# A change to a kernel

A Trainium2 kernel in raw Bass. Each change is traced through the code before it is run; then its result is given, and at the end why.

## The inputs

From the reference program:

~~~python
D_MODEL = 2048
BATCH = 1
SEQ = 256
DEPTH = 1
CHUNK = 64
EPS = 1e-6
ATTN_HEADS = 16
ATTN_KV_HEADS = 2
ATTN_HEAD_DIM = 64
ATTN_GROUP = ATTN_HEADS // ATTN_KV_HEADS
ATTN_WIDTH = ATTN_HEADS * ATTN_HEAD_DIM
ATTN_KV_WIDTH = ATTN_KV_HEADS * ATTN_HEAD_DIM
WINDOW = 128
WINDOW_CHUNKS = WINDOW // CHUNK
HG_WIDTH = D_MODEL - ATTN_WIDTH
HG_EXPAND = 128
HG_HEADS = HG_WIDTH // HG_EXPAND
HG_KEY_DIM = HG_EXPAND
HG_VAL_DIM = HG_WIDTH // HG_HEADS
HG_KEY_WIDTH = HG_HEADS * HG_KEY_DIM
D_MIX = ATTN_WIDTH + HG_WIDTH
D_FF = 5632
CONV_WIDTH = 3
SPLIT_SIZES = (ATTN_WIDTH, ATTN_KV_WIDTH, ATTN_KV_WIDTH, HG_KEY_WIDTH, HG_KEY_WIDTH, HG_WIDTH, HG_WIDTH)
SPLIT_POINTS = tuple(int(s) for s in np.cumsum(SPLIT_SIZES)[:-1])
D_IN_PROJ = int(sum(SPLIT_SIZES))
kernel_name = "hybrid_swa_hgrn2_convffn"
_drawn_inputs = setup_inputs
def setup_inputs(seed: int = 0) -> dict:
    key = jax.random.key(seed)
    ks = jax.random.split(key, 16)
    nrm = jax.random.normal
    return {
        "x": nrm(ks[0], (BATCH, SEQ, D_MODEL), jnp.float32),
        "attn_norm": 1.0 + 0.02 * nrm(ks[1], (DEPTH, D_MODEL), jnp.float32),
        "w_in": nrm(ks[2], (DEPTH, D_MODEL, D_IN_PROJ), jnp.float32) * D_MODEL ** -0.5,
        "q_norm": 1.0 + 0.02 * nrm(ks[3], (DEPTH, ATTN_HEAD_DIM), jnp.float32),
        "k_norm": 1.0 + 0.02 * nrm(ks[4], (DEPTH, ATTN_HEAD_DIM), jnp.float32),
        "attn_sinks": 0.5 * nrm(ks[5], (DEPTH, ATTN_HEADS), jnp.float32),
        "hg_lb_logits": 0.5 * nrm(ks[6], (DEPTH + 1, HG_KEY_WIDTH), jnp.float32),
        "hg_norm": 1.0 + 0.02 * nrm(ks[7], (DEPTH, HG_VAL_DIM), jnp.float32),
        "w_out": nrm(ks[8], (DEPTH, D_MIX, D_MODEL), jnp.float32) * D_MIX ** -0.5,
        "ffn_norm": 1.0 + 0.02 * nrm(ks[9], (DEPTH, D_MODEL), jnp.float32),
        "w_ffn_up": nrm(ks[10], (DEPTH, D_MODEL, 2 * D_FF), jnp.float32) * D_MODEL ** -0.5,
        "ffn_conv_w": nrm(ks[11], (DEPTH, CONV_WIDTH, 2 * D_FF), jnp.float32) * CONV_WIDTH ** -0.5,
        "ffn_conv_b": 0.01 * nrm(ks[12], (DEPTH, 2 * D_FF), jnp.float32),
        "w_ffn_down": nrm(ks[13], (DEPTH, D_FF, D_MODEL), jnp.float32) * D_FF ** -0.5,
    }
def setup_inputs(seed=0):
    import zlib
    import numpy as np
    out = dict(_drawn_inputs(seed))
    spreads = {}
    factors = {'attn_norm': 3.967,
     'q_norm': 8.0,
     'k_norm': 8.0,
     'attn_sinks': 8.0,
     'hg_norm': 6.236,
     'ffn_norm': 11.593,
     'ffn_conv_b': 24.499}
    for name, (base, spread) in spreads.items():
        noise = np.random.default_rng([zlib.crc32(name.encode()), seed]).standard_normal(out[name].shape)
        drawn = base * np.exp(spread * noise) if base else spread * noise
        out[name] = __import__('jax').numpy.asarray(drawn.astype(out[name].dtype))
    for name, factor in factors.items():
        out[name] = (out[name] * factor).astype(out[name].dtype)
    return out
~~~

## The kernel

This version passes the check below. Parts that the changes do not touch are left out, as marked.

~~~python
import concourse.bass as bass
from concourse import mybir
from contextlib import ExitStack
F32 = mybir.dt.float32
F32R = mybir.dt.float32r
I32 = mybir.dt.int32
ACT = mybir.ActivationFunctionType
ALU = mybir.AluOpType
AX = mybir.AxisListType.X
P = 128
D_MODEL, SEQ, CHUNK = 2048, 256, 64
EPS = 1e-6
HEADS, KV_HEADS, HEAD_DIM = 16, 2, 64
HG_HEADS, HG_DIM = 8, 128
D_FF, CONV = 5632, 3
KT = D_MODEL // P
KT_FF = D_FF // P
TT = SEQ // P
RING = 4
HALF_UNIT = 512
FREE = 1
BANK_PAIRS = 2
GC = 256
GT = 512
Q_GROUPS = HEADS * HEAD_DIM // GC
PAIRS = HG_HEADS // 2
COL_Q, COL_KV = 0, HEADS * HEAD_DIM
COL_HQ = COL_KV + 2 * KV_HEADS * HEAD_DIM
COL_HF = COL_HQ + HG_HEADS * HG_DIM
COL_HI = COL_HF + HG_HEADS * HG_DIM
COL_HG = COL_HI + HG_HEADS * HG_DIM
BLOCK = 4
LEVELS = [4, 8, 16, 32, 64]
MASKED_LEVELS = LEVELS[:-1]
NARROW = 32
NL = len(LEVELS)
HALF = P // 2
UP_GROUPS = D_FF // GC
UP_PAIRS = D_FF // GT
OUT_GROUPS = D_MODEL // GT
COLUMN_TILES = [slice(0, HALF), slice(HALF, P)]
NARROW_TILES = [slice(k, k + NARROW) for k in range(0, P, NARROW)]
CHUNKS = KT // 4
Q_F0 = 1 + Q_GROUPS
QUADS_OUT = KT // 8
Q_OUT = Q_F0 + 4 * PAIRS
Q_UP = Q_OUT + QUADS_OUT * OUT_GROUPS
# ... lines 48 to 62 stand in the diff
              for at in range(QUADRUPLES)] for pair in range(COLUMN_PAIRS)]
ADDED_BEHIND = (23, "a")
MERGE_BEHIND = [(22, "a"), (43, "b")]
OLD_RING = 4
SLOTS = 4
SMALL_SLOT = SLOTS - 1
def slots_in_turn():
    slot_of, turn = [None] * OLD_RING, 0
    for kind in KINDS[OLD_RING:]:
        if kind in "CD":
            slot_of.append(SMALL_SLOT)
        else:
            slot_of.append(turn % SMALL_SLOT)
            turn += 1
# ... lines 77 to 84 stand in the diff
G_DOWN = G_UP + 2 * UP_GROUPS
KEYS = 2 * P
PENALTIES = 12
FAR = -1e34
ROW = P * 4
EXP_MAX = 2.0 ** 62
FORGET_MIN = 2.0 ** -63
def hybrid_layer(nc, x, attn_norm, w_in, q_norm, k_norm, sinks, lb_logits, hg_norm, w_out,
                 ffn_norm, w_up, conv_w, conv_b, w_down, out):
    ctx = ExitStack()
    with ctx:
        def sb(name, shape, dt=F32):
            return ctx.enter_context(nc.sbuf_tensor(name, shape, dt))
        def sem(name):
            return ctx.enter_context(nc.semaphore(name))
        def align_next(name):
            start = nc.sbuf_base + -nc.sbuf_base % 32
            if start % ROW:
                sb(name, [P, (-start % ROW) // 4])
        align_next("ahead_of_tiles")
        more_start = nc.sbuf_base
        sb("more_sums", [P, 14 * 256])
        xt = sb("xt", [P, TT, D_MODEL])
        xt_region = [nc.sbuf_base - TT * D_MODEL * 4, nc.sbuf_base]
        hs = sb("hs", [P, KT, 2 * SEQ], F32R)
        hs_region = [nc.sbuf_base - KT * 2 * SEQ * 4, nc.sbuf_base]
        raw = sb("raw", [P, RING, 1024])
        w_hi = sb("w_hi", [P, RING, 1024], F32R)
        w_lo = sb("w_lo", [P, RING, 1024], F32R)
# ... lines 114 to 134 stand in the diff
        LB = 2 * KT
        Q_GAIN = LB + 2 * HG_HEADS
        K_GAIN = Q_GAIN + 1
        HG_GAIN = Q_GAIN + 2
        C_BIAS = N_SMALL
        def conv_col(tap):
            return N_SMALL + (1 + tap) * N_CONV
        def region(name, size):
            align_next("ahead_of_" + name)
            sb(name, [P, size // 4])
            return [nc.sbuf_base - size, nc.sbuf_base]
        def sb_at(place, name, shape, dt=F32):
            size = 4
            for n in shape[1:]:
                size *= n
            start = place[0]
            place[0] += size
            place[0] += -place[0] % ROW
            assert place[0] <= place[1], name
            return nc.alloc_sbuf_tensor_at(name, shape, dt, offset=start)
        early = region("early_region", 18 * ROW)
        place = list(early)
        ident = sb_at(place, "ident", [P, P])
# ... lines 158 to 164 stand in the diff
        tile_start = sb_at(place, "tile_start", [P, 2 * SEQ])
        dist = sb_at(place, "dist", [P, KEYS])
        place = list(small)
        U = sb_at(place, "U", [P, 2, SEQ + 2])
        C = sb_at(place, "C", [P, 3, 2, SEQ])
        large = region("large_region", KT_FF * 2 * SEQ * 4)
        place = list(large)
        mix = sb_at(place, "mix", [P, KT, 2 * SEQ], F32R)
        FE = sb_at(place, "FE", [P, 2, SEQ])
        setup_place = list(place)
        QE = sb_at(place, "QE", [P, 2, SEQ])
        GE = sb_at(place, "GE", [P, TT, GC])
        OG = sb_at(place, "OG", [P, TT, 2, P])
        V = sb_at(place, "V", [P, TT, 2 * P])
        SG = sb_at(place, "SG", [P, 2 * SEQ])
        SQ = sb_at(place, "SQ", [P, 2 * SEQ])
        RS = sb_at(place, "RS", [P, 2 * SEQ])
        ST = sb_at(place, "ST", [P, 2, 3, P])
        shared = list(place)
        K = sb_at(place, "K", [P, 2, SEQ])
        LF = sb_at(place, "LF", [P, 2 * SEQ])
        B = sb_at(place, "B", [P, 2 * SEQ])
        XK = sb_at(place, "XK", [P, NL, 2 * SEQ])
        QB = sb_at(place, "QB", [P, 2 * SEQ])
        KB = sb_at(place, "KB", [P, 2 * SEQ])
        twice_centre = sb_at(place, "twice_centre", [P, 2 * SEQ // BLOCK])
        ahead_of_e = list(place)
        E = sb_at(place, "E", [P, NL + 1, 2, 2 * SEQ // 2])
        penalty = sb_at(ahead_of_e, "penalty", [P, PENALTIES, KEYS])
        place = list(setup_place)
        apart = sb_at(place, "apart", [P, KEYS])
        place = [large[0] + KT // 2 * 2 * SEQ * 4, large[0] + KT * 2 * SEQ * 4]
        kz = sb_at(place, "kz", [P, KV_HEADS * 2, SEQ])
        vt = sb_at(place, "vt", [P, 3, P])
        QN = sb_at(place, "QN", [P, 2, SEQ])
        PR = sb_at(place, "PR", [P, 4, KEYS])
        top = sb_at(place, "top", [P, 4, TT])
        place = list(setup_place)
        PT = sb_at(place, "PT", [P, 2, 2, 2, 2, P])
        exp_sink = sb("exp_sink", [P, 2, TT, 4])
        den = sb("den", [P, 2, TT, 4])
        place = list(shared)
        squares = sb_at(place, "squares", [P, TT, D_MODEL])
        place = list(large)
        gated = sb_at(place, "gated", [P, KT_FF, 2 * SEQ], F32R)
        place = list(early)
        s_tiles = [(sb_at(place, f"s_hi{n}", [P, 3, P], F32R), sb_at(place, f"s_lo{n}", [P, 3, P], F32R))
                   for n in range(3)]
        place = [more_start, xt_region[1]]
        s_tiles += [(sb_at(place, f"s_hi{n}", [P, 3, P], F32R), sb_at(place, f"s_lo{n}", [P, 3, P], F32R))
                    for n in range(3, RESIDENT_SUMS - 1)]
        s_tiles.append((sb("s_hi_top", [P, 3, P], F32R), sb("s_lo_top", [P, 3, P], F32R)))
        at_the_end = gated[:, KT_FF - 2:KT_FF, 0:3 * P]
        s_tiles += [[at_the_end[:, n, :].rearrange("p (c m) -> p c m", m=P) for n in range(2)]] * PARKED_SUMS
        parked_sums = sb_at(list(small), "parked_sums", [P, PARKED_SUMS, 2, 3, P], F32R)
        sums_in_dram = nc.dram_tensor("s_parked", (P, PARKED_SUMS * 2 * 3 * P), F32)
        sums_in_dram_v = sums_in_dram.ap().rearrange("p (s n m) -> p s n m", n=2, m=3 * P)
        x2 = sb_at(list(small), "x2", [P, TT, 2 * GT])
# ... lines 223 to 234 left out
        bank = [ctx.enter_context(nc.psum_tensor(f"bank{i}", [P, 512], F32)) for i in range(8)]
        loaded = [sem(f"loaded{i}") for i in range(RING)]
        units_hi = sem("units_hi")
        units_split = sem("units_split")
# ... lines 239 to 285 left out
        silu_a, ab_made, gated_hi, gated_lo = (
            sem("silu_a"), sem("ab_made"), sem("gated_hi"), sem("gated_lo"))
# ... lines 288 to 315 left out
        bank_rows = bank[5]
# ... lines 317 to 339 left out
        def is_seven(pair, at):
            return PATTERNS[pair][at] == "S"
        def seven_of(pair, at):
            return pair * SEVENS + SEVEN_AT[pair].index(at)
        def third_sum_in_dram(q):
            pair, at = divmod(q, QUADRUPLES)
            return is_seven(pair, at) and K_PAIR_AT[pair][at] in THIRD_SUM_IN_DRAM
        def third_sums_loaded(q):
            n = sum(third_sum_in_dram(m) and SLOT_OF[m] == SLOT_OF[q] for m in range(OLD_RING, q + 1))
# ... lines 349 to 353 left out
        def last_piece_in(q, piece, same_place, blocks):
            last = []
            for n in range(*blocks(q, piece).indices(7)):
                users = [piece_number(m, p) for m in range(OLD_RING, q) if same_place(m) for p in pieces_of(m)
                         if n in range(*blocks(m, p).indices(7))]
                if users:
                    last.append(users[-1])
            return max(last) if last else None
        def raw_piece_before(q, piece):
            return last_piece_in(q, piece, lambda m: SLOT_OF[m] == SLOT_OF[q], raw_blocks_of)
        def hi_piece_before(q, piece):
            return last_piece_in(q, piece, lambda m: m % HI_SLOTS == q % HI_SLOTS, blocks_of)
        LAST_OLD = piece_number(OLD_RING - 1, "b")
        def blocks_of(q, piece):
            if is_seven(*divmod(q, QUADRUPLES)):
                return {"a": slice(0, 2), "b": slice(2, 5), "c": slice(5, 7)}[piece]
            if KINDS[q] in "Dd":
                return {"a": slice(3, 5), "b": slice(5, 7)}[piece]
            return {"a": slice(0, 2), "b": slice(5, 7)}[piece]
        def raw_blocks_of(q, piece):
            if SLOT_OF[q] == SMALL_SLOT:
                return {"a": slice(0, 2), "b": slice(2, 4)}[piece]
            return blocks_of(q, piece)
        def slot_of(q, piece, as_lo):
            if SLOT_OF[q] == SMALL_SLOT:
                return slot3["ab".index(piece)][as_lo][:, :, :]
            return slots[SLOT_OF[q]][as_lo][:, blocks_of(q, piece), :]
        def raw_of(q, piece):
            return slot_of(q, piece, 0)
        def lo_slot(q, piece):
            return slot_of(q, piece, 1)
        def hi_slot(q, piece):
            return hi_slots[q % HI_SLOTS][:, blocks_of(q, piece), :]
        def in_large_slot(q):
            return KINDS[q] in "cd"
        def loaded_of(q, piece):
            return (four_loaded if in_large_slot(q) else down_loaded)[piece][SLOT_OF[q]]
        def down_loads(q):
            n = sum(is_seven(*divmod(m, QUADRUPLES)) + 1 for m in range(OLD_RING, q + 1)
                    if SLOT_OF[m] == SLOT_OF[q] and in_large_slot(m) == in_large_slot(q))
            return 16 * n
        def wait_for_down(engine, q, piece):
            engine.wait_ge(loaded_of(q, piece), down_loads(q))
        def wait_until_used(engine, number):
            engine.wait_ge(units_used, number + 1 + RING)
        sums_of = [[bank[2], bank[3], bank[6], bank[7]], [bank[0], bank[1], bank[4], bank[5]]]
        def bank_c(pair, t, b):
            return sums_of[pair][2 * t + b]
        def bank_p1(pair):
            return sums_of[1 - pair][0]
        def bank_q5(pair):
            return sums_of[1 - pair][1]
        def bank_p6(pair):
            return sums_of[1 - pair][2]
        def bank_p7(pair):
            return sums_of[1 - pair][3]
        def out_columns(pair, b):
            return slice((2 * pair + b) * GT, (2 * pair + b + 1) * GT)
        def out_both(pair):
            return slice(2 * pair * GT, 2 * (pair + 1) * GT)
# ... lines 414 to 420 stand in the diff
        AS_MERGED = [(1, 0), (0, 0), (0, 1), (1, 1)]
        LAST_BANKS = [(b, t) for b in range(2) for t in range(TT)]
        def halves(ap, width):
            v = ap.rearrange("p (n two w) -> p n two w", two=2, w=width)
            return v[:, :, 0, :], v[:, :, 1, :]
        block = ctx.enter_context(nc.Block())
        @block.sync
        def _(sp):
            def load_unit(quad, i, view, row, rows_n, col, cols_n):
                sp.wait_ge(units_split, quad * RING + i + 1)
                sp.dma_start(raw[:, i, :].rearrange("p (k n) -> p k n", k=rows_n),
                             view[:, row:row + rows_n, bass.ds(col, cols_n)]).then_inc(loaded[i], 16)
            def load_channels(quad, view, col):
                for i in range(RING):
                    load_unit(quad, i, view, 4 * i, 4, col, GC)
            for t in range(TT):
                sp.dma_start(xt[:, t, :], x_v[:, t, :]).then_inc(x_loaded[t], 16)
            for half, loads in enumerate((half_loaded, loaded[0])):
                sp.dma_start(raw[:, 0, half * HALF_UNIT:(half + 1) * HALF_UNIT].rearrange("p (k n) -> p k n", k=2),
                             w_in_v[:, 2 * half:2 * half + 2, COL_KV:COL_KV + GC]).then_inc(loads, 16)
            for i in range(1, RING):
                load_unit(0, i, w_in_v, 4 * i, 4, COL_KV, GC)
            sp.dma_start(rows[LB:LB + 2 * HG_HEADS, 0, :], lb_logits.rearrange("l (h c) -> (l h) c", c=P))\
                .then_inc(small_loaded, 16)
            for i in range(2):
                c = slice(i * HEAD_DIM, (i + 1) * HEAD_DIM)
                sp.dma_start(rows[Q_GAIN:Q_GAIN + 1, 0, c], q_norm).then_inc(small_loaded, 16)
                sp.dma_start(rows[K_GAIN:K_GAIN + 1, 0, c], k_norm).then_inc(small_loaded, 16)
            sp.dma_start(rows[HG_GAIN:HG_GAIN + 1, 0, :], hg_norm).then_inc(small_loaded, 16)
            sp.dma_start(rows[0:N_CONV, 1, :], conv_b.rearrange("a (r c) -> (a r) c", c=P))\
                .then_inc(conv_loaded, 16)
            for tap in range(CONV):
                sp.dma_start(rows[0:N_CONV, 2 + tap, :],
                             conv_w[tap:tap + 1, :].rearrange("a (r c) -> (a r) c", c=P))\
                    .then_inc(conv_loaded, 16)
            sp.dma_start(sink[:, :], sinks.broadcast_to([P, HEADS])).then_inc(conv_loaded, 16)
            with sp.Fori(0, Q_GROUPS) as g:
                load_channels(g + 1, w_in_v, g * GC + COL_Q)
            def load_i_and_g(quad, j):
                for u in range(2 * RING):
                    q, i = quad + u // RING, u % RING
                    sp.wait_ge(units_split, q * RING + i + 1)
                    for k in range(2):
                        sp.dma_start(raw[:, i, k * GT:(k + 1) * GT].rearrange("p (a n) -> p a n", a=2),
                                     w_ig_v[:, 2 * u + k, :, bass.ds(j * GC, GC)]).then_inc(loaded[i], 16)
            load_channels(Q_F0, w_in_v, COL_HF)
            load_channels(Q_F0 + 1, w_in_v, COL_HQ)
            with sp.Fori(0, PAIRS - 1) as j:
                load_i_and_g(j * 4 + Q_F0 + 2, j)
                load_channels(j * 4 + Q_F0 + 4, w_in_v, j * GC + COL_HF + GC)
                load_channels(j * 4 + Q_F0 + 5, w_in_v, j * GC + COL_HQ + GC)
            load_i_and_g(Q_OUT - 2, PAIRS - 1)
            with sp.Fori(0, OUT_GROUPS) as n:
                for c in range(QUADS_OUT):
                    for i in range(RING):
# ... lines 476 to 481 left out
            def fetch_sums(pair):
                if pair == 0:
                    sp.wait_ge(gated_lo, UP_GROUPS)
# ... lines 485 to 489 left out
            def fetch_x2(pair, part):
# ... lines 491 to 493 left out
                if part == X2_PARTS_APART:
                    wait_until_used(sp, piece_number(q_of(pair, SEVEN_AT[pair][LAST_PARKED_TURN]), "c"))
                sp.dma_start(x2[:, t, b * GT:(b + 1) * GT], parked_v[:, t, out_columns(pair, b)]).then_inc(x2_back, 16)
            def load_old(q):
                for r, piece in enumerate("ab"):
                    unit = piece_number(q, piece)
                    sp.wait_ge(units_split, unit + 1)
                    sp.dma_start(raw[:, unit % RING, :], w_down_v[:, 2 * K_PAIR_AT[0][q] + r, out_both(0)])\
# ... lines 502 to 510 left out
            def load_seven(pair, at):
                q, n = q_of(pair, at), K_PAIR_AT[pair][at]
# ... lines 513 to 525 left out
            def load_four(pair, at):
                q = q_of(pair, at)
                for r, piece in enumerate("ab"):
                    wait_for_slot(q, piece)
                    sp.dma_start(raw_of(q, piece).rearrange("p b m -> p (b m)"),
                                 w_down_v[:, 2 * K_PAIR_AT[pair][at] + r, out_both(pair)])\
                        .then_inc(loaded_of(q, piece), 16)
            for q in range(OLD_RING):
                load_old(q)
            wait_until_used(sp, Q_DOWN * RING - 1)
            sp.wait_ge(sums_added, 16 * (2 * SEVENS + len(THIRD_SUM_IN_DRAM)))
            for pair in range(COLUMN_PAIRS):
                for at in range(QUADRUPLES):
                    if q_of(pair, at) < OLD_RING:
# ... lines 540 to 546 left out
                    for part in range(len(X2_PARTS)):
                        if at == X2_BACK_AT[pair][part]:
                            fetch_x2(pair, part)
        @block.gpsimd
        def _(pool):
# ... lines 552 to 560 left out
            pool.memset(eps[:, :], EPS)
# ... lines 562 to 595 left out
            def wait_for_step(step):
                unit = FIRST_SUM_UNIT + step * SUM_STEP[0] // SUM_STEP[1]
                if unit >= SUM_PAUSE[0]:
                    unit += SUM_PAUSE[1] - SUM_PAUSE[0]
# ... lines 600 to 603 left out
            for n in range(SEVENS):
# ... lines 605 to 607 left out
                for j in range(1, 3 if n in THIRD_SUM_IN_DRAM else 2):
# ... lines 609 to 612 left out
                for j in range(0, 3 if n in THIRD_SUM_IN_DRAM else 2, 2):
# ... lines 614 to 622 left out
        def _(act):
# ... lines 624 to 632 left out
            def inverse_rms(t, n):
                act.activation(ss[:, t:t + 1], ss[:, t:t + 1], ACT.Ln, scale=1.0 / D_MODEL,
                               bias=eps[:, :]).then_inc(x_rms, 1)
                act.wait_ge(x_rms, n + 1)
                act.activation(ss[:, t:t + 1], ss[:, t:t + 1], ACT.Exp, scale=-0.5).then_inc(x_rs, 1)
            def second_hi_round(k, t, n, out_b):
                act.wait_ge(x_transposed, n + 1)
                for i in range(4):
                    col = X_GAIN[1] + 4 * k + i
                    last = act.activation(hs[:, 4 * k + i, t * P:(t + 1) * P], out_b[:, i * P:(i + 1) * P],
                                          ACT.Identity, scale=cols[:, col:col + 1])
                last.then_inc(h_hi, 1)
            def high_parts_of_x(n, tokens):
                for i in range(2):
                    tile = 2 * n + i
                    last = act.activation(hs[:, tile, tokens],
                                          bank_x[n][:, i * SEQ + tokens.start:i * SEQ + tokens.stop],
                                          ACT.Identity, scale=cols[:, X_GAIN[0] + tile:X_GAIN[0] + tile + 1])
# ... lines 651 to 681 left out
            act.activation(neg_ss[:, :], ss[:, :], ACT.Identity, scale=-1.0).then_inc(negated, 1)
# ... lines 683 to 689 left out
            def k_rms():
                act.wait_ge(att_mean, 1)
                act.activation(RS[:, 0:SEQ], bank_k_mean[:, 0:SEQ], ACT.Ln, bias=eps[:, :]).then_inc(att_ln, 1)
                act.wait_ge(att_ln, 1)
                act.activation(RS[:, 0:SEQ], RS[:, 0:SEQ], ACT.Exp, scale=-0.5).then_inc(att_rs, 1)
            def scale_of_queries(g):
# ... lines 696 to 698 left out
                for t in range(TT):
                    last = act.activation(q_scale[:, :, t, :], head_means[g][:, :, t, :], ACT.Ln, bias=q_eps[:, t:t + 1])
# ... lines 701 to 768 left out
            def hg_mix_hi(j):
                act.wait_ge(o_turned, j + 1)
                act.activation(mix[:, 2 * j + KT // 2:2 * j + 2 + KT // 2, 0:SEQ],
                               bank_o[:, :].rearrange("p (a t) -> p a t", a=2),
                               ACT.Identity, scale=cols[:, HG_GAIN:HG_GAIN + 1]).then_inc(hg_hi, 1)
# ... lines 774 to 822 left out
            def f_slot_of_next(j, quad, last=False):
                act.wait_ge(units_used, (quad + 1) * RING)
                for t in range(TT):
                    done = act.activation(V[:, t, :], bank_ig[j][t][:, OF_I], ACT.Identity, scale=ss[:, t:t + 1])
# ... lines 827 to 829 left out
                for t in range(TT):
                    done = act.activation(SG[:, t * GC:(t + 1) * GC], bank_ig[j][t][:, OF_G], ACT.Exp,
                                          scale=neg_ss[:, t:t + 1])
# ... lines 833 to 837 left out
                for n in range(TT * 2):
                    done = act.activation(SQ[:, n * P:(n + 1) * P], bank_o[:, n * P:(n + 1) * P], ACT.Square,
                                          accum_out=o_ss[:, n:n + 1])
                done.then_inc(o_squared, 1)
                act.wait_ge(o_squared, j + 1)
                act.activation(o_ss[:, :], o_ss[:, :], ACT.Ln, scale=1.0 / HG_DIM, bias=eps[:, :])\
                    .then_inc(o_ln, 1)
                act.wait_ge(o_ln, j + 1)
                act.activation(o_ss[:, :], o_ss[:, :], ACT.Exp, scale=-0.5).then_inc(o_rs, 1)
# ... lines 847 to 890 left out
            def last_tap(work, c_tile, ab, g):
                act.wait_ge(groups_evacuated, work + BANK_PAIRS + G_UP + 1)
                for c in range(2):
                    col = g * 2 + ab * (N_CONV // 2) + c
                    act.activation(C[:, c_tile, c, :], U[:, c, 2:SEQ + 2], ACT.Identity,
                                   scale=cols[:, col + conv_col(2):col + conv_col(2) + 1],
                                   bias=cols[:, col + C_BIAS:col + C_BIAS + 1]).then_inc(tap2, 1)
# ... lines 898 to 946 left out
            def hi_of(pair, at):
                q = q_of(pair, at)
                for piece in pieces_of(q):
# ... lines 950 to 953 left out
                    if q == OLD_RING:
                        act.wait_ge(units_split, {"a": LAST_OLD - 3, "b": LAST_OLD - 1, "c": LAST_OLD}[piece] + 1 + RING)
                    elif q == OLD_RING + 1:
# ... lines 957 to 966 left out
            for pair in range(COLUMN_PAIRS):
                for at in range(QUADRUPLES):
                    if q_of(pair, at) >= OLD_RING:
# ... lines 970 to 983 left out
        def _(dve):
# ... lines 985 to 997 left out
            def second_lo_round(k, t, n, out_b):
                dve.wait_ge(h_hi, n + 1)
                for i in range(4):
                    col = X_GAIN[1] + 4 * k + i
                    tokens = slice(t * P, (t + 1) * P)
                    last = dve.scalar_tensor_tensor(hs[:, 4 * k + i, SEQ + t * P:SEQ + (t + 1) * P],
                                                    out_b[:, i * P:(i + 1) * P], cols[:, col:col + 1],
# ... lines 1005 to 1007 left out
            def low_parts_of_x(n, tokens):
                for i in range(2):
                    tile = 2 * n + i
                    last = dve.scalar_tensor_tensor(hs[:, tile, SEQ + tokens.start:SEQ + tokens.stop],
                                                    bank_x[n][:, i * SEQ + tokens.start:i * SEQ + tokens.stop],
                                                    cols[:, X_GAIN[0] + tile:X_GAIN[0] + tile + 1],
# ... lines 1014 to 1018 left out
                low_parts_of_x(n, slice(P if n == 0 else 0, SEQ)).then_inc(h_lo, 1)
            def take(quad, src, dst):
                dve.wait_ge(units_used, (quad + 2) * RING)
                dve.tensor_tensor(dst, src[:, :].rearrange("p (a t) -> p a t", a=2),
                                  x_rms_row[:, :].rearrange("p (a t) -> p a t", a=1).broadcast_to([P, 2, SEQ]),
                                  ALU.mult).then_inc(w_in_taken, 1)
            def take_halves(n, banks, dst):
                add_halves(n, banks, dst).then_inc(halves_added, 1)
                dve.wait_ge(halves_added, n - Q_GROUPS + 1)
                dve.tensor_tensor(dst, dst,
                                  x_rms_row[:, :].rearrange("p (a t) -> p a t", a=1).broadcast_to([P, 2, SEQ]),
                                  ALU.mult).then_inc(w_in_taken, 1)
            def add_halves(n, banks, dst):
                for b in range(2):
                    dve.wait_ge(halves_copied, 2 * n + b + 1)
                    last = dve.tensor_tensor(dst[:, b, :], banks[b][:, 0:SEQ], RS[:, b * SEQ:(b + 1) * SEQ], ALU.add)
                return last
            dve.memset(all_mean[:, :], 1.0 / HG_DIM).then_inc(all_mean_made, 1)
            for b in (2, 3):
                last = dve.memset(bank[b][:, KEYS:], 0.0)
            last.then_inc(banks_cleared, 1)
            dve.memset(head_mean[:, :], 0.0).then_inc(mean_cleared, 1)
            dve.wait_ge(mean_cleared, 1)
            for h in range(2):
                s = slice(h * HEAD_DIM, (h + 1) * HEAD_DIM)
                dve.memset(head_mean[s, s], 1.0 / HEAD_DIM)
            dve.wait_ge(rows_transposed, 1)
            dve.tensor_copy(cols[:, 0:KT], bank[0][:, 0:KT]).then_inc(cols_made, 1)
            dve.wait_ge(cols_made, 1)
            dve.wait_ge(front_hi, 1)
            low_parts_of_x(0, slice(0, P)).then_inc(front_lo, 1)
            dve.wait_ge(half_loaded, 16)
            dve.tensor_copy(w_hi[:, 0, 0:HALF_UNIT], raw[:, 0, 0:HALF_UNIT]).then_inc(half_hi, 1)
            dve.wait_ge(half_hi, 1)
            dve.tensor_tensor(w_lo[:, 0, 0:HALF_UNIT], raw[:, 0, 0:HALF_UNIT], w_hi[:, 0, 0:HALF_UNIT].bitcast(F32),
                              ALU.subtract).then_inc(half_split, 1)
            first_lo(0)
            dve.wait_ge(units_hi, 1)
            dve.tensor_tensor(w_lo[:, 0, HALF_UNIT:], raw[:, 0, HALF_UNIT:], w_hi[:, 0, HALF_UNIT:].bitcast(F32),
                              ALU.subtract).then_inc(units_split, 1)
            first_lo(1)
            for k in range(1, CHUNKS):
                first_lo(2 * k)
                make_lo(0, k)
                first_lo(2 * k + 1)
            make_lo(1, 0)
            dve.wait_ge(pool_done, 1)
            far = apart[:, 0:P].bitcast(I32)
            first, second = slice(0, CHUNK), slice(CHUNK, P)
            later = apart[first, P:KEYS]
            dve.tensor_scalar(later, far[first], float(CHUNK), None, ALU.add).then_inc(dist_made, 1)
            dve.scalar_tensor_tensor(dist[:, 0:P], far, -1.0, far, ALU.mult, ALU.min).then_inc(dist_made, 1)
            dve.scalar_tensor_tensor(dist[second, P:KEYS], far[second], -1.0, far[second], ALU.mult, ALU.min)
            dve.wait_ge(dist_made, 2)
            dve.scalar_tensor_tensor(dist[first, P:KEYS], later, -1.0, later, ALU.mult, ALU.min)\
                .then_inc(dist_made, 1)
# ... lines 1075 to 1081 stand in the diff
            dve.tensor_reduce(ss[:, :], ss_part[:, :, 0:2], AX, ALU.add).then_inc(q_eps_from, 1)
            dve.wait_ge(q_eps_from, 1)
            dve.tensor_scalar(q_eps[:, :], ss[:, :], EPS / D_MODEL, EPS * EPS, ALU.mult, ALU.add).then_inc(x_summed, 1)
            dve.wait_ge(cols_made, 2)
            l0, l1 = cols[:, LB:LB + HG_HEADS], cols[:, LB + HG_HEADS:LB + 2 * HG_HEADS]
            dve.scalar_tensor_tensor(qk_gain[:, :], cols[:, Q_GAIN:Q_GAIN + 1], HEAD_DIM ** -0.5,
                                     cols[:, K_GAIN:K_GAIN + 1], ALU.mult, ALU.mult)
            dve.tensor_scalar(neg_sink[:, :], sink[:, :], -1.0, None, ALU.mult)
            dve.tensor_tensor(lb_t[:, 0, :], l0, l1, ALU.max).then_inc(param_step, 1)
            dve.wait_ge(param_step, 1)
            dve.tensor_tensor(lb_t[:, 1, :], l0, lb_t[:, 0, :], ALU.subtract)
            dve.tensor_tensor(lb_t[:, 2, :], l1, lb_t[:, 0, :], ALU.subtract).then_inc(param_step, 1)
            make_lo(1, 2)
            dve.wait_ge(param_exp, 1)
            dve.tensor_tensor(lb_t[:, 3, :], lb_t[:, 1, :], lb_t[:, 2, :], ALU.add).then_inc(param_step, 1)
            dve.wait_ge(param_step, 3)
            dve.reciprocal(lb_t[:, 0, :], lb_t[:, 3, :]).then_inc(param_step, 1)
            dve.wait_ge(param_step, 4)
            dve.tensor_tensor(lb[:, :], lb_t[:, 1, :], lb_t[:, 0, :], ALU.mult).then_inc(param_step, 1)
            dve.wait_ge(param_step, 5)
            dve.tensor_scalar(one_lb[:, :], lb[:, :], -1.0, 1.0, ALU.mult, ALU.add).then_inc(params_made, 1)
            dve.wait_ge(params_made, 1)
            make_lo(1, 3)
            dve.wait_ge(row_made, 1)
            take(0, bank[0], FE[:, :, :])
            make_lo(2, 0)
            dve.wait_ge(att_rs, 1)
            dve.scalar_tensor_tensor(QN[:, 0, :], FE[:, 0, :], qk_gain[:, :], RS[:, 0:SEQ],
                                     ALU.mult, ALU.mult).then_inc(k_normed, 1)
            dve.wait_ge(k_normed, 1)
            for g in range(KV_HEADS):
                for half in range(2):
                    dve.tensor_copy(kz[half * HEAD_DIM:(half + 1) * HEAD_DIM, 2 * g + half, :],
                                    QN[g * HEAD_DIM:(g + 1) * HEAD_DIM, 0, :]).then_inc(kz_made, 1)
            dve.wait_ge(kz_made, 4)
            make_lo(2, 1)
            add_halves(0, banks_att[1], QN).then_inc(w_in_taken, 1)
            make_lo(2, 2)
            make_lo(2, 3)
            def bias_and_max(g, pair):
                first = g * 4 + 2 * pair
                dve.wait_ge(scores_made, g * 4 + 4)
                dve.wait_ge(att_rs, g + 2)
                for half in range(2):
                    h, n = 2 * pair + half, first + half
                    if g:
                        dve.wait_ge(p_transposed, n - 3)
                    dve.wait_ge(penalties_made, n + 1)
                    for t in range(TT):
                        k = slice(t * P, (t + 1) * P)
                        last = dve.scalar_tensor_tensor(PR[:, h, k],
                                                        bank_s[half][:, pair * KEYS + t * P:pair * KEYS + (t + 1) * P],
                                                        q_scale[:, pair, t, half:half + 1],
                                                        penalty[:, n % PENALTIES, k], ALU.mult, ALU.add)
                    last.then_inc(biased, 1)
# ... lines 1137 to 1182 left out
            def hg_mix_lo(j):
                dve.wait_ge(hg_hi, j + 1)
                rows_of = slice(2 * j + KT // 2, 2 * j + 2 + KT // 2)
                dve.scalar_tensor_tensor(mix[:, rows_of, SEQ:2 * SEQ],
                                         bank_o[:, :].rearrange("p (a t) -> p a t", a=2),
                                         cols[:, HG_GAIN:HG_GAIN + 1], mix[:, rows_of, 0:SEQ].bitcast(F32),
# ... lines 1189 to 1310 left out
            def f_slot_of_next(j, quad, last=False):
# ... lines 1312 to 1314 left out
                for t in range(TT):
                    last_of = dve.scalar_tensor_tensor(GE[:, t, :], bank_ig[j][t][:, OF_G], ss[:, t:t + 1],
# ... lines 1317 to 1321 left out
                for t in range(TT):
                    for h in range(2):
                        n = t * 2 + h
                        last_of = dve.scalar_tensor_tensor(OG[:, t, h, :], bank_o[:, n * P:(n + 1) * P],
                                                           o_ss[:, n:n + 1], GE[:, t, h * P:(h + 1) * P],
# ... lines 1327 to 1366 left out
            dve.tensor_reduce(ss[:, :], ss_part[:, :, :], AX, ALU.add).then_inc(x_summed, 1)
# ... lines 1368 to 1376 left out
            def taps(work, c_tile, ab, g, quad):
# ... lines 1378 to 1380 left out
                for tap, before, after in ((1, tap2, tap1), (0, tap1, tap0)):
                    for c in range(2):
                        col = g * 2 + ab * (N_CONV // 2) + c + conv_col(tap)
                        dve.wait_ge(before, work * 2 + c + 1)
                        dve.scalar_tensor_tensor(C[:, c_tile, c, :], U[:, c, tap:tap + SEQ],
                                                 cols[:, col:col + 1], C[:, c_tile, c, :],
# ... lines 1387 to 1391 left out
            def b_work(g, work):
# ... lines 1393 to 1401 left out
                dve.tensor_tensor(gated[:, g * 2:g * 2 + 2, SEQ:2 * SEQ], C[:, 1, :, :],
                                  gated[:, g * 2:g * 2 + 2, 0:SEQ].bitcast(F32), ALU.subtract)\
                    .then_inc(gated_lo, 1)
# ... lines 1405 to 1407 left out
            def sums_of_activations(g):
                blocks = C[:, 1, :, :].rearrange("p c (t m) -> p (c t) m", t=TT)
                a11, a21, a12, a22 = [blocks[:, n, :] for n in range(4)]
                dve.wait_ge(gated_lo, g + 1)
# ... lines 1412 to 1488 left out
            for pair in range(COLUMN_PAIRS):
                for at in range(QUADRUPLES):
                    if q_of(pair, at) >= OLD_RING:
# ... lines 1492 to 1501 left out
        def _(pe):
# ... lines 1503 to 1654 left out
            for i in range(1, RING):
                first_unit(i)
                if i == 2:
                    pe.wait_ge(second_gains_loaded, 16)
                    pe.wait_ge(small_loaded, 16 * (1 + 4 + 1))
                    pe.wait_ge(conv_loaded, 16 * (1 + CONV + 1))
                    pe.wait_ge(cols_made, 1)
                    transpose(bank_rows[:, 0:N_SMALL], rows[0:N_SMALL, 0, :], N_SMALL)
                    for c in range(1 + CONV):
                        at = N_SMALL + c * N_CONV
                        last = transpose(bank_rows[:, at:at + N_CONV], rows[0:N_CONV, 1 + c, :], N_CONV)
                    last.then_inc(rows_transposed, 1)
            def spread_rms(n):
                pe.wait_ge(x_rs, (n + 1) * TT)
                for t in range(TT):
                    last = transpose(banks_row[n][:, t * P:(t + 1) * P], ss[:, t:t + 1].broadcast_to([P, P]))
# ... lines 1671 to 1900 left out
            def hi_and_lo(q, piece, m):
                if q < OLD_RING:
# ... lines 1903 to 1905 left out
            def four(pair, at):
                q = q_of(pair, at)
                for r, piece in enumerate("ab"):
                    pe.wait_ge(units_split, piece_number(q, piece) + 1 + RING)
                    for n, (b, t) in enumerate(AS_MERGED if pair == 1 and at == 0 and r == 0 else LAST_BANKS):
                        if pair == 1 and at == 0 and r == 0:
                            pe.wait_ge(banks_merged, n + 1)
                        last = three(bank_c(pair, t, b), *of_gated(2 * K_PAIR_AT[pair][at] + r, t),
                                     *hi_and_lo(q, piece, b),
                                     at == 0 and r == 0, at == QUADRUPLES - 1 and r == 1)
                        if at == QUADRUPLES - 1 and r == 1 and (b, t) != LAST_BANKS[-1]:
                            last.then_inc(bank_done, 1)
                    last.then_inc(units_used, 1)
            def last_by_banks(pair):
                at = QUADRUPLES - 1
                q = q_of(pair, at)
                def add(n, r, c=slice(0, GT), dst=None, start=False):
                    b, t = LAST_BANKS[n]
                    piece = "ab"[r]
                    pe.wait_ge(units_split, piece_number(q, piece) + 1 + RING)
                    w_hi_of, w_lo_of = hi_and_lo(q, piece, b)
                    return three(bank_c(pair, t, b)[:, c] if dst is None else dst,
                                 *of_gated(2 * K_PAIR_AT[pair][at] + r, t), w_hi_of[:, c], w_lo_of[:, c],
                                 start, r == 1)
                for n in range(len(LAST_BANKS) - 1):
                    add(n, 0)
                    add(n, 1).then_inc(bank_done, 1)
                add(3, 0, FIRST_HALF)
                add(3, 1, FIRST_HALF).then_inc(bank_done, 1)
                pe.wait_ge(banks_merged, 4 * (pair + 1))
                add(3, 0, SECOND_HALF, last_half(pair), True)
                add(3, 1, SECOND_HALF, last_half(pair)).then_inc(units_used, 2)
            def seven(pair, at):
                q, n = q_of(pair, at), K_PAIR_AT[pair][at]
                turn = SEVEN_AT[pair].index(at)
                first, final = turn == 0, turn == SEVENS - 1
                if n >= RESIDENT_SUMS:
                    pe.wait_ge(sums_back, 16 * (pair + 1))
                    s_hi, s_lo = [parked_sums[:, n - RESIDENT_SUMS, r, :, :] for r in range(2)]
                else:
                    s_hi, s_lo = s_tiles[n]
                sum_3, minus_sum_4, sum_1 = [(s_hi[:, m, :], s_lo[:, m, :]) for m in range(3)]
                sum_2 = of_gated(2 * n, 1)
                pe.wait_ge(units_split, piece_number(q, "a") + 1 + RING)
                three(bank_q5(pair), *sum_1, *hi_and_lo(q, "a", 0), first, final)
                three(bank_c(pair, 0, 0), *minus_sum_4, *hi_and_lo(q, "a", 1), False, False).then_inc(units_used, 1)
                pe.wait_ge(units_split, piece_number(q, "b") + 1 + RING)
                three(bank_p1(pair), *of_gated(2 * n, 0), *hi_and_lo(q, "b", 0), first, final)
                three(bank_c(pair, 0, 1), *of_gated(2 * n + 1, 0), *hi_and_lo(q, "b", 1), False, False)
                three(bank_p6(pair), *sum_2, *hi_and_lo(q, "b", 2), first, final).then_inc(units_used, 1)
                pe.wait_ge(units_split, piece_number(q, "c") + 1 + RING)
                three(bank_p7(pair), *sum_3, *hi_and_lo(q, "c", 0), first, final)
                three(bank_c(pair, 1, 1), *of_gated(2 * n + 1, 1), *hi_and_lo(q, "c", 1), False, False)\
                    .then_inc(units_used, 1)
            for pair in range(COLUMN_PAIRS):
                for at in range(QUADRUPLES):
                    if pair == 0 and at == 0:
                        pe.wait_ge(groups_evacuated, G_DOWN + BANK_PAIRS - 2)
                    if pair == 0 and at == SEVEN_AT[0][0]:
                        pe.wait_ge(groups_evacuated, G_DOWN + BANK_PAIRS)
                        pe.wait_ge(s_split, SEVENS)
                    if pair == 0 and at == QUADRUPLES - 1:
                        pe.wait_ge(gated_lo, UP_GROUPS)
                    if pair == 1 and at == SEVEN_AT[1][0]:
                        pe.wait_ge(out_added, 4)
                    if pair == 1 and at == QUADRUPLES - 1:
                        last_by_banks(pair)
                    elif is_seven(pair, at):
                        seven(pair, at)
                    else:
                        four(pair, at)
_INS = ["x", "attn_norm", "w_in", "q_norm", "k_norm", "attn_sinks", "hg_lb_logits", "hg_norm", "w_out",
        "ffn_norm", "w_ffn_up", "ffn_conv_w", "ffn_conv_b", "w_ffn_down"]
_LAYER = {"w_in", "w_out", "w_ffn_up", "ffn_conv_w", "w_ffn_down"}
def kernel(**inputs):
    import numpy as _np
    import concourse.bacc as _bacc
    from concourse import mybir as _mybir
    from concourse.bass_utils import run_bass_kernel_spmd as _run
    nc = _bacc.Bacc("TRN2", target_bir_lowering=False, num_devices=1, dynamic_dma_scratch_size=SCRATCH)
    arrays, args = {}, []
    for name in _INS:
        a = _np.ascontiguousarray(inputs[name])
        if name in _LAYER or name == "x":
            a = a[0]
        arrays[f"in_{name}_dram"] = a
        args.append(nc.dram_tensor(f"in_{name}_dram", a.shape, _mybir.dt.from_np(a.dtype),
                                   kind="ExternalInput").ap())
    out = nc.dram_tensor("out_dram", (SEQ, D_MODEL), _mybir.dt.float32, kind="ExternalOutput").ap()
    hybrid_layer(nc, *args, out)
    r = _run(nc, [arrays], core_ids=[0])
    return r.results[0]["out_dram"].reshape(1, SEQ, D_MODEL)
~~~

## The check

Each version is built for the chip and then run in the instruction-level simulator with its race detector on. The run must end, and the outputs must be finite and agree with the reference within bounds. A version can fail by a data race, a semaphore race, a deadlock, NaN or inf, wrong values, a read of memory that it has not written, or a refusal by the build. The simulator fills memory that was never written with NaN and refuses most reads of bytes that still belong to an earlier tile.

## Change 1, to the kernel above

~~~diff
--- before.py
+++ after.py
@@ -48,15 +48,15 @@
 Q_DOWN = Q_UP + 2 * UP_GROUPS
 QUADRUPLES = KT_FF // 2
 COLUMN_PAIRS = OUT_GROUPS // 2
-PATTERNS = ["CCCCSSSSSSSSDSSSSSSSSc", "CcSSSDSSSSSSSDSSSSSSCc"]
+PATTERNS = ["CCCCSSSSSSSSSSSSSSSSSc", "CcSSSSSSSSSDSSSSSSSSCc"]
 KINDS = "".join(PATTERNS)
 SEVENS = PATTERNS[0].count("S")
 SEVEN_AT = [[at for at, kind in enumerate(pattern) if kind == "S"] for pattern in PATTERNS]
 EIGHT_AT = [[at for at, kind in enumerate(pattern) if kind != "S"] for pattern in PATTERNS]
 RESIDENT_SUMS = 14
 PARKED_SUMS = SEVENS - RESIDENT_SUMS
-THIRD_SUM_IN_DRAM = (1, 4, 7, 10, 13)
-LAST_PARKED_TURN = 6
+THIRD_SUM_IN_DRAM = tuple(range(0, 17, 2))
+LAST_PARKED_TURN = 8
 FIRST_PARKED_TURN = LAST_PARKED_TURN - PARKED_SUMS + 1
 SEVEN_ORDER = [*range(FIRST_PARKED_TURN), *range(RESIDENT_SUMS, SEVENS), *range(FIRST_PARKED_TURN, RESIDENT_SUMS)]
 K_PAIR_AT = [[SEVEN_ORDER[SEVEN_AT[pair].index(at)] if at in SEVEN_AT[pair] else SEVENS + EIGHT_AT[pair].index(at)
@@ -77,8 +77,8 @@
     return slot_of
 SLOT_OF = slots_in_turn()
 HI_SLOTS = 2
-SUM_STEP = (7, 2)
-FIRST_SUM_UNIT, SUM_PAUSE = 20, (30, 38)
+SUM_STEP = (3, 1)
+FIRST_SUM_UNIT, SUM_PAUSE = 18, (30, 38)
 SCRATCH = 1024
 G_OUT = 0
 G_UP = G_OUT + OUT_GROUPS
@@ -114,21 +114,19 @@
         consts_start = nc.sbuf_base
         neg_sink = sb("neg_sink", [P, HEADS])
         sink = sb("sink", [P, HEADS])
-        eps = sb("eps", [P, 1])
         N_SMALL = 2 * HG_HEADS + 3 + 2 * KT
         N_CONV = 2 * D_FF // P
-        cols = sb("cols", [P, N_SMALL + (1 + CONV) * N_CONV])
+        N_COLS = N_SMALL + (1 + CONV) * N_CONV
+        cols = sb("cols", [P, N_COLS + 2 + TT])
+        eps, qk_gain, q_eps = cols[:, N_COLS:N_COLS + 1], cols[:, N_COLS + 1:N_COLS + 2], cols[:, N_COLS + 2:N_COLS + 2 + TT]
+        norms = sb("norms", [P, 4 * TT])
+        ss, neg_ss, o_ss = norms[:, 0:TT], norms[:, TT:2 * TT], norms[:, 2 * TT:4 * TT]
         lb = sb("lb", [P, HG_HEADS])
         one_lb = sb("one_lb", [P, HG_HEADS])
         lb_t = sb("lb_t", [P, 4, HG_HEADS])
-        qk_gain = sb("qk_gain", [P, 1])
-        q_eps = sb("q_eps", [P, TT])
         q_scale = sb("q_scale", [P, 2, TT, 2])
-        ss = sb("ss", [P, TT])
         ss_part = sb("ss_part", [P, TT, OUT_GROUPS])
         x_rms_row = sb("x_rms_row", [P, SEQ])
-        neg_ss = sb("neg_ss", [P, TT])
-        o_ss = sb("o_ss", [P, TT * 2])
         partial_of_p7 = nc.alloc_sbuf_tensor_at("partial_of_p7", [P, GT], F32, offset=consts_start)[:, :]
         assert consts_start + GT * 4 <= nc.sbuf_base
         X_GAIN = [0, KT]
@@ -158,7 +156,7 @@
         head_mean = sb_at(place, "head_mean", [P, P])
         all_mean = sb_at(place, "all_mean", [P, P])
         rows = sb_at(place, "rows", [P, 1 + 1 + CONV, P])
-        small = region("small_region", 8704)
+        small = region("small_region", 9216)
         place = list(small)
         level_mask = sb_at(place, "level_mask", [P, NL - 1, TT, HALF])
         block_mask = sb_at(place, "block_mask", [P, TT, P])
@@ -414,7 +412,7 @@
         X2_PARTS = [(1, 1), (1, 0), (0, 0), (0, 1)]
         X2_PARTS_APART = 2 - (PARKED_SUMS - 1)
         SUMS_BACK_AT = [5, 7]
-        X2_BACK_AT = [[5, 14, 17, 20], [13, 15, 17, 19]]
+        X2_BACK_AT = [[15, 17, 19, 20], [14, 16, 18, 19]]
         FIRST_HALF, SECOND_HALF = slice(0, GT // 2), slice(GT // 2, GT)
         def last_half(pair):
             return bank_q5(pair)[:, FIRST_HALF]
@@ -1075,7 +1073,7 @@
             dve.memset(dist[first, CHUNK:P], FAR).then_inc(dist_made, 1)
             dve.wait_ge(rows_transposed, 2)
             dve.tensor_copy(cols[:, KT:N_SMALL], bank_rows[:, KT:N_SMALL])
-            dve.tensor_copy(cols[:, N_SMALL:], bank_rows[:, N_SMALL:N_SMALL + (1 + CONV) * N_CONV])\
+            dve.tensor_copy(cols[:, N_SMALL:N_COLS], bank_rows[:, N_SMALL:N_SMALL + (1 + CONV) * N_CONV])\
                 .then_inc(cols_made, 1)
             make_lo(1, 1)
             dve.wait_ge(x_squared, 2 * TT)
~~~

### Trace

1. The hunks in order.
   - Hunk 1: `PATTERNS`, `THIRD_SUM_IN_DRAM`, `LAST_PARKED_TURN`; through these `SEVENS`, `PARKED_SUMS`, `SEVEN_ORDER`, `K_PAIR_AT`, `SLOT_OF`.
   - Hunk 2: `SUM_STEP`, `FIRST_SUM_UNIT`, the pacing of the Pool queue.
   - Hunk 3: `eps`, `qk_gain`, `q_eps` become columns of `cols`; `ss`, `neg_ss`, `o_ss` become columns of `norms`; `partial_of_p7` lies over other bytes.
   - Hunk 4: `small_region` goes from 8704 to 9216 bytes.
   - Hunk 5: `X2_BACK_AT`.
   - Hunk 6: the end column of the DVE copy into `cols`.

2. Pattern counts. The first string is 4 C, 17 S, 1 c, 22 in all. The second is C c, 9 S, D, 8 S, C c, also 22. `QUADRUPLES` is 44 // 2 = 22, so both fit, and `SEVENS` = 17 in both. `PARKED_SUMS` = 3 and `FIRST_PARKED_TURN` = 8 - 3 + 1 = 6. `SEVEN_ORDER` is 0..5, 14..16, 6..13: 17 distinct entries. The eights get 17..21, five of them in each pattern. No index is missing or doubled.

3. Slots. From q = 4, S and c take turns over slots 0 to 2; C at 22, D at 33 and C at 42 take `SMALL_SLOT`. `ADDED_BEHIND` (23, "a") and `MERGE_BEHIND` (22, "a"), (43, "b") still name a c, a C and a c, all with those pieces. `last_piece_in` and `down_loads` recompute from `KINDS`. `blocks_of` has an entry for each kind used. These follow the patterns by construction.

4. Does an eight now read `gated` too early? At pair 0, at = 3, the index was 19 and is now 20, so `of_gated(2 * K_PAIR_AT[pair][at] + r, t)` reads tiles 40 and 41, made by group 20. The PE waits at at = 0 for `groups_evacuated` >= `G_DOWN + BANK_PAIRS - 2` = `G_UP` + 44. By `last_tap`, work w is evacuated at w + 2 + `G_UP` + 1, so this covers w = 41, perhaps the b half of group 20: evacuated, not gated. The stronger wait, `G_DOWN + BANK_PAIRS`, stands only at `SEVEN_AT[0][0]` = 4, after at = 3. So this wait alone does not close it.

5. What else holds at = 3? `four` waits on `units_split` for units of q = 3, the seventh and eighth old units. In every printed line `units_split` is raised by a DVE subtract, and the ring has four units, so these two can be split only after the PE has used units of q = 1. That is after work 43 in PE order and, by the wait at at = 0, after evacuation of work 41. `taps(work, c_tile, ab, g, quad)` takes a quad, which suggests splits interleaved with works: quad 43 beside work 41, the first old quad beside work 42, the second beside work 43. On that reading, the subtract for q = 3 comes after `gated_lo` of group 20 in the DVE's queue. The Trainium skill's PSUM page calls the VectorE queue strict FIFO, and its VectorE page says the next op does not start until the pipe empties unless unheld. The interleaving itself is in lines left out, so this place stays a risk rather than a finding.

6. Parked sums. `parked_sums` is [128, 3, 2, 3, 128]: 3·2·3·128·4 = 9216 bytes, exactly the new region. The staging place `at_the_end` is tiles 42 and 43 of group 21, shared by three sums; sum 16 comes from group 16, ahead of group 21. The waits between the three stagings are left out; two stagings already needed one.

7. `parked_sums` against `U` and `C`. `U` takes 2064 rounded to 2560, `C` takes 6144, ending at 8704. The fetch now covers `C[:, 2]` as well. `sp.wait_ge(gated_lo, UP_GROUPS)` precedes it. Sums are of groups 0..16, so `C[:, 1]` has no sum reader after group 21's gating. The readers of `C[:, 2]` feed the gating, as far as the printed lines show.

8. `parked_sums` against `x2`. `x2` is 8192 bytes, and part (1, 1) at 6144..8192 used to lie apart. Now `X2_PARTS_APART` = 2 - 2 = 0, so part 0 itself waits for the last parked turn's piece "c", and later parts follow on the same SP queue. Turn 8 is at = 12 in pair 0 and at = 10 in pair 1; the first fetches stand at 15 and 14. Loads three slots deep never need the x2 data first, so no cycle arises.

9. The second `fetch_sums`, at 7, overwrites pair 0's `x2`, now including (1, 1). The PE's first seven of pair 1 waits `out_added` >= 4, and the SP load for at = 6 or 7 needs the slot of at = 3 or 4 released, so all four additions precede it. Whether an output store still reads those bytes is settled in lines 485 to 489, left out. First parked use is turn 6: at = 10 in pair 0, at = 8 in pair 1, both behind the fetches at 5 and 7.

10. Pacing. Steps give units 18, 21, 24, 27, then 30 + 8 = 38. With 4·17 + 2·9 = 86 steps the last is 18 + 255 + 8 = 281, below the 292 units ahead of the down phase; the old last was 20 + 255 + 8 = 283. The SP wait, 16·(34 + 9), uses the same names.

11. Constants. The start is a multiple of 512, since every earlier tile is. Old: 64 + 64 + 32 + 1632 + 32 + 32 + 128 + 32 + 32 = 2048, then 96 + 1024 + 64, 3232 in all, padded to 3584. New: 64 + 64 + 1632 (407·4 = 1628) + 32 + 32 + 32 + 128 + 32 + 32 = 2048, then `x_rms_row` to 3072, with no pad. That saves 512, exactly what `small_region` gains. Total space does not grow, and the assert holds.

12. `partial_of_p7` now covers `norms`, `q_scale` and `ss_part` too, but stops at `x_rms_row`. `ss` is last needed for the second rms spread, before the down phase; `q_scale` and `o_ss` belong to attention and the recurrence. The partial of p7 belongs to the down phase. `cols` and `eps` were already under it.

13. New views. `eps` is written by `pool.memset(eps[:, :], EPS)`, `q_eps` and `qk_gain` by the DVE. The copy now ends at `N_COLS`, and its source is 352 wide: 403 - 51 = 352. Without hunk 6 the shapes would disagree. Column reads reach `N_COLS` - 1 at most, and with the copy ending at `N_COLS` no tail column is touched by two writers. Slices of slices such as `ss[:, t:t + 1]` are ordinary, and `far[first]` does the same to an access pattern.

14. Weighing. Counts, bytes and waits scale together, with no certain fault found. The riskiest new access is the PE's read of `gated` tiles 40 and 41 at at = 3, held by `pe.wait_ge(units_split, piece_number(q, piece) + 1 + RING)` behind the DVE's order. If that fails, a data race would come first, followed in likelihood by the `x2` overwrite. The forecast is a pass.

Verdict before the run: it passes the check (chance of passing: 66 in 100).

### Result

The version failed with a data race.

~~~text
RaceCondition: Single-core race (core 0)
READ(gated_87) without proper synchronization with prior op WRITE(gated_87) which is Activation instruction #761, but this READ is only synchronized with Activation instructions through #760.
Prior Instruction I-2898 : ACT TensorCopy wait:S[ab_made]>=22 out=[dt.float32r@gated_87_set+20480:[[22528, 128], [512, 2], [1, 256]]] in=[dt.float32@C_59_set+512:[[1536, 128], [1, 512]]]  update:S[gated_hi]++1
Current Instruction I-9148 :  PE Matmult wait:S[units_split]>=303 out=[dt.float32@bank2_set:[[512, 128], [1, 512]]] in=[dt.float32r@w_hi_set+2048:[[4096, 128], [1, 512]], dt.float32r@gated_87_set+20480:[[22528, 128], [1, 128]]] start_tensor_calc=False stop_tensor_calc=False tile_size=(128, 128) tile_position=(0, 0) 
  F
~~~

## Trying a fix

Steps 4 and 5 found it: the PE's `units_split` >= 303 is q = 3, piece "a", at pair 0, at = 3. It reads `gated` + 20480, tile 40 of group 20, synchronized only through Activation #760, while the write is #761. The PE needs `gated_lo` >= 21.

~~~diff
--- before.py
+++ after.py
@@ -1960,4 +1960,6 @@
                     if pair == 0 and at == 0:
                         pe.wait_ge(groups_evacuated, G_DOWN + BANK_PAIRS - 2)
+                    if pair == 0 and at == OLD_RING - 1:
+                        pe.wait_ge(gated_lo, K_PAIR_AT[0][at] + 1)
                     if pair == 0 and at == SEVEN_AT[0][0]:
                         pe.wait_ge(groups_evacuated, G_DOWN + BANK_PAIRS)
~~~

The 21st `gated_lo` follows group 20's subtract, which reads the high part, so both halves are ordered before the PE's read. The 22nd increment comes later from the same DVE queue. The last old splits need only units of q = 1, already used, so a deadlock is unlikely unless left-out lines ask for q = 3 first. The `x2` and parked-sum overlaps remain the main risk. Chance of passing: 80 in 100.

The patched version passed the check.

The run confirms that `gated_lo` >= 21 ahead of at = 3 closes the reported race, with no deadlock and no second fault shown; the patched version was not run on a chip. It is a cure: the added wait puts the read behind the write that the message names. That earlier splits wait only for q = 1 rests partly on left-out lines. The eights at 0 to 2, on groups 17 to 19, also lack a printed gating wait; the passing run reported no race on them, so what orders them is partly in lines left out.

## Why change 1 failed

The deciding rule is in the Trainium skill's architecture page: engines run in parallel unless a semaphore orders them. Evacuation of a work does not order the gating of its group, and a wait on a weight split orders an activation only if the split comes behind that activation's write.

Before the change, at = 3 took index 16 + 3 = 19, one group earlier. No printed PE wait named gating there either, so the order likely came with the wait on the splits, through left-out lines. `SEVENS` going from 16 to 17 moved each of the four leading eights on by one group, and at = 3 moved past what that wait carries. The next printed PE wait that names the gating of group 20, `pe.wait_ge(gated_lo, UP_GROUPS)`, comes only at at = 21.

A chip could therefore read old bytes of tile 40 and give wrong sums; whether it does depends on timing, not run.

The trace in hindsight. Step 4 found the place and rightly said the `groups_evacuated` wait does not close it. Step 5 went wrong: "On that reading, the subtract for q = 3 comes after `gated_lo` of group 20 in the DVE's queue." The interleaving of splits and works was guessed from a parameter named `quad`; step 14 repeats it as what holds the read, and the pass rested on it. Step 14's "Counts, bytes and waits scale together" is false for the same place: the index at at = 3 went up by one, while the PE's waits ahead of it stayed as they were. Step 4's label for work 41, "the b half of group 20", is likewise in no printed line, and it is wrong.

The printed code gave reason to keep it as the finding: `G_DOWN + BANK_PAIRS - 2` stops at work 41, the index had moved on by a group, and no printed PE line waits on `gated_hi` or `gated_lo` before at = 3. That the kernel above passes shows nothing about group 20, which it does not read there.

The `x2` overwrite, named second in step 14, stands unchanged in the patched version, and no race was reported there. The byte counts in step 11 recount correctly.

To carry over. When a pattern change raises the index that an early consumer reads, compare its producer's group with what the consumer's waits prove finished; evacuation of a work is not gating of its group, and a wait on weight splits orders the writes of activations only if those splits are themselves ordered behind the writes. Where the lines that would show this are left out, treat the order as open.
